# A change to a kernel

A Trainium2 kernel in raw Bass. Each change is traced through the code before it is run; then its result is given, and at the end why.

## The inputs

From the reference program:

~~~python
D_MODEL = 1024
BATCH = 1
SEQ = 256
DEPTH = 2
N_HEADS = 16
HEAD_DIM = D_MODEL // N_HEADS
Q_BLOCK = 128
POOL_WINDOWS = (2, 4, 8, 16)
N_POOL_GROUPS = len(POOL_WINDOWS)
POOL_CH = D_MODEL // N_POOL_GROUPS
N_EXPERTS = 32
N_EXPERT_GROUPS = 4
EXPERTS_PER_GROUP = N_EXPERTS // N_EXPERT_GROUPS
TOPK_GROUPS = 1
TOP_K = 2
D_FF_EXPERT = D_MODEL // 2
EXPERT_BLOCK = 256
N_MIXERS = 2
N_ATTN = (DEPTH + 1) // 2
N_POOL = DEPTH // 2
RMS_EPS = 1e-6
N_EVEN = (DEPTH + 1) // 2
N_ODD = DEPTH // 2
M_WIDTH = D_MODEL // 2
M_HEADS = 4
M_HEAD_DIM = M_WIDTH // M_HEADS
M_CONV = 4
QKV_BLOCK = 4
M_CHUNK = 64
S_WIDTH = D_MODEL // 2
S_GROUP = 16
S_GROUPS = S_WIDTH // S_GROUP
S_STATE = 64
DT_MIN = 1e-3
DT_MAX = 1e-1
IN_EVEN = 2 * M_WIDTH + S_WIDTH
MIX_EVEN = M_WIDTH + S_WIDTH
H_EXPAND = 128
H_HEADS = D_MODEL // H_EXPAND
H_WIDTH = H_HEADS * H_EXPAND
H_CHUNK = 64
IN_ODD = 4 * H_WIDTH
D_FF = -(-8 * D_MODEL // (3 * 256)) * 256
EPS = 1e-6
_drawn_inputs = setup_inputs
def setup_inputs(seed=0):
    out = dict(first_inputs(seed))
    for name, value in second_inputs(seed + 1).items():
        if name != "x":
            out[name + "_2"] = value
    return out
def setup_inputs(seed=0):
    import zlib
    import numpy as np
    out = dict(_drawn_inputs(seed))
    spreads = {}
    factors = {'ab_conv_b_2': 4.808,
     'ab_a_re_2': 200.0,
     'ab_b_glu_2': 27.221,
     'c_lb_raw_2': 7.749,
     'ab_a_im_2': 31.6,
     'ab_log_dt_2': 34.472,
     'ab_b_re_2': 43.696,
     'ab_b_im_2': 43.944,
     'ab_c_re_2': 43.12,
     'ab_c_im_2': 44.504}
    for name, (base, spread) in spreads.items():
        noise = np.random.default_rng([zlib.crc32(name.encode()), seed]).standard_normal(out[name].shape)
        drawn = base * np.exp(spread * noise) if base else spread * noise
        out[name] = __import__('jax').numpy.asarray(drawn.astype(out[name].dtype))
    for name, factor in factors.items():
        out[name] = (out[name] * factor).astype(out[name].dtype)
    return out
~~~

## The kernel

This version passes the check below. Parts that the changes do not touch are left out, as marked.

~~~python
from contextlib import ExitStack
import numpy as np
import concourse.bass as bass
from concourse import mybir
ALU = mybir.AluOpType
ACT = mybir.ActivationFunctionType
F32 = mybir.dt.float32
I32 = mybir.dt.int32
U32 = mybir.dt.uint32
AX = mybir.AxisListType
P = 128
D = 1024
S = 256
TT = S // P
KD = D // P
N_HEADS, HEAD_DIM = 16, 64
WINDOWS = (2, 4, 8, 16)
N_EXPERTS, N_GROUPS, D_FF = 32, 4, 512
GROUP = N_EXPERTS // N_GROUPS
SLOTS = 32
QUAD = P // SLOTS
FIRST_QUADS = N_EXPERTS // QUAD
MORE = 2 * S // SLOTS
QUADS = FIRST_QUADS + MORE // QUAD
M_WIDTH, M_HEADS, M_CONV = 512, 4, 4
M_DIM = M_WIDTH // M_HEADS
S_WIDTH, S_GROUPS, S_STATE, S_GROUP = 512, 32, 64, 16
S_PAIRS = S_GROUPS // 2
# ... lines 29 to 34 stand in the diff
def shape_constants():
    p = np.arange(P)[:, None]
    c = np.arange(P)[None, :]
# ... lines 38 to 43 stand in the diff
        "mask_ts": np.where(c > p, NEG, 0.0),
        "mask_st": np.where(p > c, NEG, 0.0),
        "iota": np.broadcast_to(c, (P, P)),
        "inverse_count": np.broadcast_to(
            np.stack([1.0 / np.minimum(t + 1, w) for w in WINDOWS]).reshape(1, -1), (P, 4 * S)),
# ... lines 49 to 56 stand in the diff
    at, where = 0, {}
    for name, a in parts.items():
        where[name] = (at, a.shape[1])
        at += a.shape[1]
    return np.concatenate([np.asarray(a, np.float32) for a in parts.values()], 1), where
CONSTANTS, CONSTANT_AT = shape_constants()
# ... lines 63 to 69 stand in the diff
        self.eng, self.sem, self.n = eng, sem, 0
    def __call__(self, ins):
        self.n += 1
        ins.then_inc(self.sem, 1)
        self.eng.wait_ge(self.sem, self.n)
        return ins
class WeightRing:
    def __init__(self, buffer, landed, used):
        self.buffer, self.landed, self.used = buffer, landed, used
        self.units = []
        self.landed_at = []
        self.total = [0] * RING
        self.next = 0
    def add(self, key, source, k, n, loads=1):
        slot = len(self.units) % RING
        self.total[slot] += 16 * loads
        self.units.append((key, source, k, n))
        self.landed_at.append(self.total[slot])
    def view(self, n, k, m):
        return self.buffer[:, n % RING, 0:k * m].rearrange("p (k m) -> p k m", k=k)
    def take(self, pe, key):
        n = self.next
        self.next += 1
        want, _, k, m = self.units[n]
        assert want == key, (want, key)
        pe.wait_ge(self.landed[n % RING], self.landed_at[n])
# ... lines 96 to 102 stand in the diff
        def sem(name):
            return ctx.enter_context(nc.semaphore(name))
        consts = sb("consts", [P, CONSTANTS.shape[1]])
        ring_buffer = sb("ring_buffer", [P, RING, UNIT])
        x = sb("x", [P, TT, D])
# ... lines 108 to 116 stand in the diff
        def const(name, rows=P):
            at, n = CONSTANT_AT[name]
            return consts[0:rows, at:at + n]
# ... lines 120 to 127 stand in the diff
            return cols[:, col_at[name] + i:col_at[name] + i + n]
        def carve():
            at = [0]
            def take(*shape, dt=F32):
                n = int(np.prod(shape))
                v = arena[:, at[0]:at[0] + n]
                at[0] += n
                assert at[0] <= 17 * 1024, at
                if dt is not F32:
                    v = v.bitcast(dt)
                names = "abcd"[:len(shape)]
                return v.rearrange(f"p ({' '.join(names)}) -> p {' '.join(names)}",
                                   **dict(zip(names, shape))) if len(shape) > 1 else v
            return take
        weights_landed = [sem(f"weights_landed{i}") for i in range(RING)]
        weights_used = sem("weights_used")
        stage_done = sem("stage_done")
        dve_step = sem("dve_step")
        ring = WeightRing(ring_buffer, weights_landed, weights_used)
        chain = {}
        uses = {"norm": 0, "turned norm": 0, "normed residual": 0}
# ... lines 149 to 154 stand in the diff
            for n, f in enumerate(programs[name]):
                if n:
                    eng.wait_ge(stage_done, 4 * n)
                if f is not None:
                    f(eng)
                eng.drain().then_inc(stage_done, 1)
        def release(pe):
            pe.drain().then_inc(weights_used, 1)
        def stream_units(first, last):
            def f(sp):
                for n in range(first, last):
                    _, source, k, m = ring.units[n]
                    if n >= RING:
                        sp.wait_ge(weights_used, n - RING + 1)
                    sp.dma_start(ring.view(n, k, m), source).then_inc(weights_landed[n % RING], 16)
            return f
        loaded = sem("loaded")
# ... lines 172 to 264 stand in the diff
            uses["turned norm"] += turn
            ssq, ms, rt, rstd = small[:, 0:2], small[:, 2:4], small[:, 4:6], small[:, 6:8]
            def act_(act):
                for t in range(TT):
# ... lines 269 to 274 stand in the diff
                        o, i = hT[:, k, :], ps[:, k // 2, (k % 2) * S:(k % 2 + 1) * S]
                        act.activation(o, i, ACT.Identity, scale=scale_cols[:, k:k + 1],
                                       bias=shift_cols[:, k:k + 1] if shift_cols is not None else 0.0)
            def dve_(dve):
                v = chain["dve"]
                dve.wait_ge(summed, TT * (u + 1))
                dve.tensor_scalar(ms, ssq, 1.0 / D, EPS, ALU.mult, ALU.add).then_inc(meaned, 1)
                dve.wait_ge(rooted, u + 1)
# ... lines 283 to 288 stand in the diff
                        o, i = hT[:, k, :], ps[:, k // 2, (k % 2) * S:(k % 2 + 1) * S]
                        if shift_cols is not None:
                            dve.tensor_scalar(o, i, scale_cols[:, k:k + 1], shift_cols[:, k:k + 1], ALU.mult, ALU.add)
# ... lines 292 to 297 stand in the diff
                for k in range(KD):
                    for t in range(TT):
                        ins = pe.transpose(ps[:, k // 2, (k % 2) * S + t * P:(k % 2) * S + (t + 1) * P],
                                           xn[:, t, k * P:(k + 1) * P], ident)
                    if k % 2:
                        ins.then_inc(turned, 1)
            stage(pe_, act_, dve_)
        def attention():
            w_in, w_o = A["attn_w_in"][0], A["attn_w_o"][0]
            n0 = len(ring.units)
# ... lines 308 to 317 stand in the diff
            probs = take(2, 2, S)
            probsT = take(2, 512)
# ... lines 320 to 326 left out
            bias_loaded = sem("attn_bias_loaded")
# ... lines 328 to 357 left out
            def take_projection(eng, n, copy):
                eng.wait_ge(p_ready, n + 1)
                if n < 16:
                    copy(qkT[:, n, :], ps[:, n % 8, 0:S]).then_inc(p_taken, 1)
                else:
                    c, t = divmod(n - 16, 2)
                    copy(v_tok[:, t, c * 512:(c + 1) * 512], ps[:, n % 8, :]).then_inc(p_taken, 1)
            def proj_dve(dve):
# ... lines 366 to 369 left out
                dve.wait_ge(bias_loaded, 16)
# ... lines 371 to 374 left out
            def proj_act(act):
                act.dma_start(fbias, A["attn_f_bias"].partition_broadcast(P).rearrange("p a h -> p (a h)")).then_inc(bias_loaded, 16)
# ... lines 377 to 393 left out
            def gate_pe(pe):
# ... lines 395 to 397 left out
                pe.matmul(ps[:, 0, 16:32], const("upto"), lf[:, 1, :], start=False, stop=True).then_inc(d, 1)
# ... lines 399 to 404 left out
            turned, copied, mixed, stored = sem("attn_turned"), sem("attn_copied"), sem("attn_mixed"), sem("attn_stored")
            N = 16
            def scores(pe, i):
                qt, pair = divmod(i, 8)
# ... lines 409 to 411 left out
                for j in range(2):
                    rows = slice(64 * j, 64 * j + 64)
                    bank = ps[:, 2 * (i % 2) + j, :]
# ... lines 415 to 420 left out
            def weigh(pe, i):
                qt, pair = divmod(i, 8)
# ... lines 423 to 425 left out
                for j in range(2):
                    for kt in range(qt + 1):
                        m = j * (qt + 1) + kt
                        ins = pe.transpose(ps[:, 4 + i % 2, m * P:(m + 1) * P], probs[:, i % 2, j, kt * P:(kt + 1) * P], ident)
                ins.then_inc(turned, 1)
# ... lines 431 to 443 stand in the diff
                for i in range(N + 2):
                    if i < N:
                        scores(pe, i)
                    if 1 <= i <= N:
# ... lines 448 to 453 stand in the diff
                    keys = (qt + 1) * P
                    act.wait_ge(biased, i + 1)
                    if i >= 2:
                        act.wait_ge(turned, i - 1)
                    for j in range(2):
                        act.activation(probs[:, i % 2, j, 0:keys], ps[:, 2 * (i % 2) + j, 0:keys], ACT.Exp,
# ... lines 460 to 465 stand in the diff
                        keys = (qt + 1) * P
                        dve.wait_ge(scored, i + 1)
# ... lines 468 to 486 left out
                        dve.tensor_copy(probsT[:, m % 2, 0:n], ps[:, 4 + m % 2, 0:n]).then_inc(copied, 1)
                    if 2 <= i:
# ... lines 489 to 495 stand in the diff
            ready = sem(f"{tag}_ready")
            scratch = xn
            def pe_(pe):
# ... lines 499 to 506 left out
            def dve_(dve):
                v = chain["dve"]
                for c in range(2):
                    for t in range(TT):
                        half = slice(512 * c, 512 * c + 512)
# ... lines 512 to 517 left out
        quad_signals = [sem("quad_" + n) for n in (
            "picked", "weighted", "w_turned", "w_copied", "g_ready", "u_ready", "silu_done", "prod_done", "xa_ready",
# ... lines 520 to 527 stand in the diff
            scores = take(TT, N_EXPERTS)
            sel = take(TT, N_EXPERTS)
# ... lines 530 to 533 left out
            group_f = take(TT)
            group_mask, penalty = take(TT, N_GROUPS), take(TT, N_GROUPS)
# ... lines 536 to 547 left out
            ended = take(MORE, N_EXPERTS)
# ... lines 549 to 559 left out
            def route_act(act):
                act.dma_start(router, A["router_w"].rearrange("(k p) e -> p k e", p=P)).then_inc(small_loaded, 16)
                act.dma_start(rbias, A["router_bias"].partition_broadcast(P)).then_inc(small_loaded, 16)
# ... lines 563 to 565 left out
            def route_pe(pe):
# ... lines 567 to 577 left out
                pe.matmul(ps[:, 1, 64:96], ones, member[:, 1, :], start=False, stop=True).then_inc(ranked, 1)
            def route_dve(dve):
# ... lines 580 to 590 left out
                for t in range(TT):
                    v(dve.max(top_group[:, t, :], group_score[:, t, :]))
# ... lines 593 to 599 stand in the diff
                    return a.rearrange("p t (g e) -> p t g e", g=N_GROUPS)
                wide = [P, TT, N_GROUPS, GROUP]
                v(dve.tensor_tensor(by_group(sel), by_group(sel), group_mask.unsqueeze(3).to_broadcast(wide), ALU.mult))
                v(dve.tensor_tensor(by_group(sel), by_group(sel), penalty.unsqueeze(3).to_broadcast(wide), ALU.add))
# ... lines 604 to 635 left out
                v(dve.tensor_tensor(slot_of, rank, first_slot.unsqueeze(1).to_broadcast(wide), ALU.add))
                v(dve.tensor_tensor(slot_of, slot_of, beyond, ALU.add))
                for t in range(TT):
                    for i in range(2):
# ... lines 640 to 646 stand in the diff
                dve.tensor_scalar(table[:, 0, :], block_expert, float(N_EXPERTS - 1), None, ALU.min)
                dve.tensor_scalar(quad_live[:, FIRST_QUADS:QUADS],
# ... lines 649 to 652 left out
            n0, UNITS = len(ring.units), 2 * RING
# ... lines 654 to 658 left out
            def load_experts(sp):
                def half(u, j, expert):
# ... lines 661 to 663 left out
                    rows = slice((phase % 2) * k * P, (phase % 2 + 1) * k * P)
                    source = w[bass.ds(expert, 1), rows, :].rearrange("a (k p) n -> p (a k) n", p=P)
                    return ring_buffer[:, (n0 + u) % RING, j * 2048:(j + 1) * 2048].rearrange("p (k n) -> p k n", k=k), source
                def load(u, j, i, expert, **cond):
                    if j == 0:
                        sp.wait_ge(weights_used, n0 + u - RING + 1 + UNITS * i)
                    to, source = half(u, j, expert)
                    sp.dma_start(to, source, **cond).then_inc(weights_landed[(n0 + u) % RING], 16)
# ... lines 672 to 675 left out
                sp.wait_ge(table_ready, r0)
                with sp.Fori(0, QUADS - FIRST_QUADS) as i:
                    quad_is_live = sp.value_load(quad_live[0:1, bass.ds(i + FIRST_QUADS, 1)], min_val=0, max_val=1)
                    with sp.If(quad_is_live > 0):
                        at = [bass.ds(QUAD * i + j, 1) for j in range(QUAD)]
# ... lines 681 to 686 left out
                    with sp.Else():
                        sp.wait_ge(weights_used, n0 + UNITS * FIRST_QUADS + UNITS * i)
                        for slot in range(RING):
                            sp.drain().then_inc(weights_landed[slot], 64)
# ... lines 691 to 696 left out
            def each_quad(eng, quad, signals, frees_units=False, steps=0):
                with eng.Fori(0, QUADS) as i:
# ... lines 699 to 701 left out
                    with eng.Else():
                        for s in signals:
                            eng.drain().then_inc(s, 1)
                        if frees_units:
                            for slot in range(RING):
                                eng.wait_ge(weights_landed[slot], base[slot] + 64 + 64 * i)
                            eng.drain().then_inc(weights_used, UNITS)
                        if steps:
                            eng.drain().then_inc(quad_step, steps)
            def gather(pe, n):
                for k in range(KD):
                    for t in range(TT):
                        ins = pe.matmul(ps[:, BXA + k // 4, (k % 4) * P:(k % 4 + 1) * P], xn[:, t, k * P:(k + 1) * P],
                                        pick[:, t, :], start=(t == 0), stop=(t == TT - 1))
                        if n is not None and k == 0 and t == 0:
                            ins.then_inc(weights_used, 1)
# ... lines 718 to 720 left out
            def quads_pe(pe):
# ... lines 722 to 730 left out
                def up(i, u0, bank, ready):
                    for phase in range(2):
                        halves = [w.rearrange("p (k n) -> p k n", k=4) for h in range(2) for w in unit(i, u0 + 2 * phase + h)]
                        for k in range(4):
                            for j in range(QUAD):
# ... lines 736 to 738 left out
                                if k == 3 and (j == 1 or j == 3 and phase == 0):
                                    ins.then_inc(weights_used, 1)
                                if u0 == 4 and phase == k == j == 0:
                                    ins.then_inc(weights_used, 1)
                    ins.then_inc(ready, 1)
                def quad(i):
# ... lines 745 to 762 left out
                    for phase in range(2):
                        halves = [w.rearrange("p (k n) -> p k n", k=2) for h in range(2) for w in unit(i, 8 + 2 * phase + h)]
                        for half, (bank, ready) in enumerate(((BU, ya_ready), (BG, yb_ready))):
                            for k in range(2):
                                for j in range(QUAD):
# ... lines 768 to 771 left out
                                    if half == k == 1 and (j == 1 or j == 3 and phase == 0):
                                        ins.then_inc(weights_used, 1)
                            if phase:
                                ins.then_inc(ready, 1)
                    for half, taken in enumerate((ya_taken, yb_taken)):
                        pe.wait_ge(taken, j0 + i + 2)
                        for t in range(TT):
                            ins = pe.matmul(ps[:, 2 * half + t, :], pick_wT[:, t, :], y[:, half * 512:(half + 1) * 512],
                                            start=False, stop=False, skip_group_check=True)
                            if half == 0 and t == 0:
                                ins.then_inc(weights_used, 1)
# ... lines 783 to 791 left out
            def quads_act(act):
# ... lines 793 to 798 left out
                def quad(i):
# ... lines 800 to 807 left out
                    act.copy(y[:, 0:512], ps[:, BU, :]).then_inc(ya_taken, 1)
                each_quad(act, quad, (silu_done, xb_taken, ya_taken))
            def quads_dve(dve):
                shape = [P, TT, P]
# ... lines 812 to 816 left out
                def build(count):
                    for n, a in enumerate((part, part2)):
                        step(dve.tensor_tensor(a, slot, dest[:, :, n:n + 1].to_broadcast(shape), ALU.is_equal), count + n + 1)
                    dve.tensor_tensor(pick, part, part2, ALU.add).then_inc(picked, 1)
                    for n, a in enumerate((part, part2)):
                        step(dve.tensor_tensor(a, a, gate[:, :, n:n + 1].to_broadcast(shape), ALU.mult), count + n + 3)
                    dve.tensor_tensor(pick_w, part, part2, ALU.add).then_inc(weighted, 1)
# ... lines 824 to 860 left out
        def pooling():
# ... lines 862 to 864 left out
            PAD = 16
# ... lines 866 to 869 left out
            def act_(act):
                act.dma_start(row_scale, A["pool_scale"][0].partition_broadcast(P)).then_inc(scale_loaded, 16)
            def pe_(pe):
# ... lines 873 to 881 left out
            def dve_(dve):
# ... lines 883 to 885 left out
                for g, window in enumerate(WINDOWS):
                    h = hT[:, 2 * g:2 * g + 2, :]
                    v(dve.tensor_copy(sums[0][:, :, PAD:], h))
                    step, at = 1, 0
                    while step < window:
                        v(dve.tensor_tensor(sums[1 - at][:, :, PAD:], sums[at][:, :, PAD:],
                                            sums[at][:, :, PAD - step:PAD + S - step], ALU.add))
                        step, at = 2 * step, 1 - at
# ... lines 894 to 896 left out
                    dve.tensor_tensor(pooledT[:, 2 * g:2 * g + 2, :], sums[at][:, :, PAD:], h, ALU.subtract).then_inc(pooled, 1)
# ... lines 898 to 908 left out
        def final_norm():
# ... lines 910 to 912 left out
            def act_(act):
                act.dma_start(row_gain, A["norm_final_g"].partition_broadcast(P)).then_inc(loaded_g, 16)
            def dve_(dve):
# ... lines 916 to 920 left out
        def normed_residual(ready, ready0, gain_row):
# ... lines 922 to 926 left out
            def act_(act):
                act.wait_ge(ready, ready0 + 4)
                act.dma_start(row_gain, gain_row.partition_broadcast(P)).then_inc(gain_loaded, 16)
                for half in range(2):
                    for t in range(TT):
                        act.activation(xn[:, t, 512 * half:512 * half + 512], ps[:, 2 * half + t, :], ACT.Square,
                                       accum_out=ssq[:, 2 * half + t:2 * half + t + 1]).then_inc(summed, 1)
                act.wait_ge(meaned, u + 1)
                act.activation(rt, ms, ACT.Sqrt).then_inc(rooted, 1)
            def dve_(dve):
# ... lines 937 to 939 left out
                dve.tensor_scalar(ms, ms, 1.0 / D, EPS, ALU.mult, ALU.add).then_inc(meaned, 1)
# ... lines 941 to 950 left out
        def project_out(tag, fT, gain_row):
            ready = sem(f"{tag}_ready")
            def pe_(pe):
# ... lines 954 to 961 left out
            act_, dve_ = normed_residual(ready, 0, gain_row)
            stage(pe_, act_, dve_)
        ffn_signals = [sem(f"ffn_{n}") for n in ("up_ready", "silu_done", "act_ready", "ready")]
        def feed_forward(layer):
            norm(col("norm_g_2", 32 * layer + 16, 8))
            w1, w3, w2 = A["ffn_w1_2"][layer], A["ffn_w3_2"][layer], A["ffn_w2_2"][layer]
            FT = F_FF // P
            chunks = [(c, min(512, F_FF - c)) for c in range(0, F_FF, 512)]
            rows = [(r, min(4, FT - r)) for r in range(0, FT, 4)]
            n0 = len(ring.units)
# ... lines 972 to 982 left out
            def pe_(pe):
                f = 0
                for c, n in chunks:
# ... lines 986 to 996 left out
                    pe.drain().then_inc(weights_used, 2)
# ... lines 998 to 1009 left out
            def act_(act):
                for f in range(FT):
                    act.wait_ge(up_ready, f0 + f + 1)
                    if f >= 2:
                        act.wait_ge(act_ready, f0 + f - 1)
                    act.activation(silu[:, f % 2, :], ps[:, f % 8, 0:S], ACT.Silu).then_inc(silu_done, 1)
                act_after(act)
            def dve_(dve):
# ... lines 1018 to 1027 left out
        def mixer_ab():
            norm(col("norm_g_2", 0, 8))
            n0 = len(ring.units)
# ... lines 1031 to 1040 left out
            PAD = M_CONV - 1
# ... lines 1042 to 1049 left out
            spread = take(3, 4, P)
# ... lines 1051 to 1074 left out
            def proj_dve(dve):
# ... lines 1076 to 1092 left out
                for n in range(3):
                    shape = [P, 4, 32, 4]
# ... lines 1095 to 1098 left out
            conv_done, qkv_ready, v_ready, taken_q, taken_v, gates_ready = (
# ... lines 1100 to 1103 left out
            def qkv_pe(pe):
                pe.wait_ge(conv_done, 1)
                for n in range(12):
# ... lines 1107 to 1109 left out
                    source = xcT[:, c, :] if which < 2 else xm[:, c, PAD:PAD + S]
# ... lines 1111 to 1221 left out
            def heads_dve(dve):
                v = chain["dve"]
                def finish(h):
                    dve.wait_ge(num_ready, h + 1)
                    o = ps[:, 4 + h % 2, :].rearrange("p (t n) -> p t n", t=TT)
                    d, r = den[:, h, :, 0], den[:, h, :, 1]
                    v(dve.tensor_copy(r, o[:, :, M_DIM]))
                    v(dve.scalar_tensor_tensor(out=d, in0=r, scalar=-1.0, in1=r, op0=ALU.mult, op1=ALU.max))
                    v(dve.tensor_tensor(d, d, m_tok[:, :, h], ALU.max))
                    v(dve.reciprocal(r, d))
                    for t in range(TT):
                        ins = dve.tensor_scalar(h_tok[:, t, h, :], o[:, t, 0:M_DIM], r[:, t:t + 1], None, ALU.mult)
                    ins.then_inc(num_taken, 1)
# ... lines 1235 to 1294 left out
            c_wide = sinT[:, 0:4, :].rearrange("p (a b) s -> p a (b s)", a=2)
# ... lines 1296 to 1298 left out
            R = S_PAIRS
# ... lines 1300 to 1321 left out
            def s5_dve(dve):
# ... lines 1323 to 1355 left out
                shape = [P, R, S_GROUP]
# ... lines 1357 to 1366 left out
                        v(dve.tensor_scalar(wide[:, :, g, :], bb[:, n], const("half")[:, g:g + 1], None, ALU.mult))
# ... lines 1368 to 1384 left out
                while m < S:
                    shape = [P, R, m]
# ... lines 1387 to 1419 left out
            def quarter_pe(pe):
                def states(c):
                    if c:
                        pe.wait_ge(bu_taken, c)
                    for q in range(4):
                        rows = slice(32 * q, 32 * q + 32)
# ... lines 1426 to 1487 left out
            def glu_act(act):
                for n in range(4):
                    act.wait_ge(glu_ready, n + 1)
                    act.activation(sig[:, n, :], ps[:, n, 0:S], ACT.Sigmoid, bias=col("ab_b_glu_2", n)).then_inc(sig_ready, 1)
# ... lines 1492 to 1500 left out
        def mixer_c():
            norm(col("norm_g_2", 32, 8))
            n0 = len(ring.units)
# ... lines 1504 to 1509 left out
            qT, kT, v_tok, gT, b = (take(8, S), take(8, S), take(TT, D), take(8, S), take(8, S))
# ... lines 1511 to 1546 left out
            def proj_act(act):
# ... lines 1548 to 1550 left out
                for n in by_act:
                    kind, i = tiles[n]
# ... lines 1553 to 1555 left out
            def proj_dve(dve):
# ... lines 1557 to 1574 left out
                for n in by_dve:
                    _, i = tiles[n]
                    dve.wait_ge(ready, n + 1)
                    c, t = divmod(i, 2)
                    dve.tensor_copy(v_tok[:, t, c * 512:(c + 1) * 512], ps[:, n % 8, :]).then_inc(taken_d, 1)
# ... lines 1580 to 1623 left out
            def heads_pe(pe):
# ... lines 1625 to 1635 left out
                def second(h):
# ... lines 1637 to 1640 left out
                    for c, (bank, at) in enumerate(((4, 0), (5, 0), (4, P))):
                        rows = slice(64 * (c % 2), 64 * (c % 2) + 64)
# ... lines 1643 to 1663 left out
            def heads_act(act):
                for h in range(8):
# ... lines 1666 to 1668 left out
                    act.copy(k_tok[:, h % 2], ps[:, h % 2, 0:S].rearrange("p (t c) -> p t c", t=TT)).then_inc(k_taken, 1)
# ... lines 1670 to 1680 left out
            def heads_dve(dve):
                v = chain["dve"]
                def finish(h):
                    dve.wait_ge(o_summed, h + 1)
                    dve.tensor_copy(xn[:, :, h * P:(h + 1) * P], ps[:, 6 + h % 2, 0:S].rearrange("p (t c) -> p t c", t=TT))\
                        .then_inc(o_taken, 1)
# ... lines 1687 to 1707 left out
            def out_dve(dve):
# ... lines 1709 to 1712 left out
                for t in range(TT):
                    o = xn[:, t, :].rearrange("p (h c) -> p h c", h=8)
                    dve.tensor_tensor(o, o, rstd[:, t, :].unsqueeze(2).to_broadcast([P, 8, P]), ALU.mult).then_inc(o_scaled, 1)
                for bank in range(4):
                    dve.wait_ge(oT_ready, bank + 1)
# ... lines 1718 to 1722 left out
            def out_pe(pe):
                pe.wait_ge(o_scaled, 2)
                for k in range(KD):
                    for t in range(TT):
                        ins = pe.transpose(ps[:, k // 2, (k % 2) * S + t * P:(k % 2) * S + (t + 1) * P],
                                           xn[:, t, k * P:(k + 1) * P], ident)
                    if k % 2:
# ... lines 1730 to 1745 stand in the diff
            elif name == "final":
                final_norm()
            elif name == "mixer_ab":
                mixer_ab()
            elif name == "ffn0":
                feed_forward(0)
            elif name == "mixer_c":
# ... lines 1753 to 1758 stand in the diff
        @block.sync
        def _(sp):
            for step in stream:
                step(sp)
            sp.wait_ge(stage_done, 4 * n_stages)
            sp.dma_start(out[0].rearrange("(t p) d -> p t d", p=P), x[:, :, :]).then_inc(out_written, 16)
            sp.wait_ge(out_written, 16)
        @block.tensor
        def _(pe):
            run_stages("pe", pe)
        @block.scalar
        def _(act):
            run_stages("act", act)
        @block.vector
        def _(dve):
# ... lines 1774 to 1776 left out
        def _(pool):
            run_stages("pool", pool)
STAGES = ["layer0", "moe0", "layer1", "moe1", "final", "mixer_ab", "ffn0", "mixer_c", "ffn1"]
INPUTS = [
    "x", "c", "norm_mix_g", "norm_ffn_g", "ada_w", "ada_b", "attn_w_in", "attn_f_bias", "attn_w_o", "pool_w",
    "pool_scale", "router_w", "router_bias", "exp_w1", "exp_w3", "exp_w2", "norm_final_g", "norm_g_2",
    "ab_w_in_2", "ab_conv_w_2", "ab_conv_b_2", "ab_wq_2", "ab_wk_2", "ab_wv_2", "ab_w_if_2", "ab_b_if_2",
    "ab_mh_gain_2", "ab_skip_2", "ab_a_re_2", "ab_a_im_2", "ab_log_dt_2", "ab_b_re_2", "ab_b_im_2",
# ... lines 1785 to 1802 stand in the diff
~~~

## The check

Each version is built for the chip and then run in the instruction-level simulator with its race detector on. The run must end, and the outputs must be finite and agree with the reference within bounds. A version can fail by a data race, a semaphore race, a deadlock, NaN or inf, wrong values, a read of memory that it has not written, or a refusal by the build. The simulator fills memory that was never written with NaN and refuses most reads of bytes that still belong to an earlier tile.

## Change 1, to the kernel above

~~~diff
--- before.py
+++ after.py
@@ -29,6 +29,7 @@
 H_HEADS, H_CHUNK = 8, 64
 F_FF = 2816
 EPS = 1e-6
+STAGE_NAMES = []
 NEG = -1e30
 UNIT = 4096
 RING = 6
@@ -38,6 +39,7 @@
     t = np.arange(S)
     parts = {
         "ident": np.eye(P),
+        "chunk_rows": np.arange(P)[:, None] % (P // 4) == np.arange(12),
         "ones": np.ones((P, P)),
         "upto": (p <= c),
         "before": (p < c),
@@ -49,8 +51,6 @@
         "quads": (np.repeat(np.arange(32), 4)[None, :] == p // 4),
         "half": (np.arange(2)[None, :] == p // 64),
         "odd16": (np.arange(2)[None, :] == (p // 16) % 2),
-        "iota4": np.broadcast_to(np.arange(4), (P, 4)),
-        "iota16": np.broadcast_to(np.arange(MORE), (P, MORE)),
         "restart": np.broadcast_to((t % H_CHUNK != 0), (P, S)),
         "bits_chunk": ((p // H_CHUNK == c // H_CHUNK) & (p <= c)),
     }
@@ -63,7 +63,7 @@
 VECTORS = [
     ("norm_mix_g", 16), ("norm_ffn_g", 16), ("c", 8), ("ab_conv_w_2", 16), ("ab_conv_b_2", 4),
     ("ab_mh_gain_2", 4), ("ab_skip_2", 4), ("ab_d_2", 4), ("ab_b_glu_2", 4), ("c_g_gain_2", 8),
-    ("c_lb_raw_2", 16), ("norm_g_2", 64),
+    ("c_lb_raw_2", 16), ("norm_g_2", 64), ("ada_b", 96),
 ]
 class Chain:
     def __init__(self, eng, sem):
@@ -96,7 +96,7 @@
         return self.view(n, k, m)
 def columns(w, c0, n):
     return w[:, c0:c0 + n].rearrange("(k p) n -> p k n", p=P)
-def build_program(nc, A, out):
+def build_program(nc, A, out, stages, probe):
     with ExitStack() as ctx:
         def sb(name, shape, dt=F32):
             return ctx.enter_context(nc.sbuf_tensor(name, shape, dt))
@@ -108,9 +108,9 @@
         xn = sb("xn", [P, TT, D])
         hT = sb("hT", [P, KD, S])
         arena = sb("arena", [P, 17 * 1024])
-        cols = sb("cols", [P, 256])
-        mod = sb("mod", [P, 6, KD])
-        gain = sb("gain", [P, 2, KD])
+        cols = sb("cols", [P, 3 * P])
+        mod = sb("mod", [P, 2, 6, KD])
+        gain = sb("gain", [P, 2, 2, KD])
         gates = sb("gates", [P, 2, D])
         small = sb("small", [P, 64])
         ps = ctx.enter_context(nc.psum_tensor("ps", [P, 8, 512], F32))
@@ -120,8 +120,8 @@
         ident, ones = const("ident"), const("ones")
         col_at, n = {}, 0
         for name, rows in VECTORS:
-            if name == "norm_g_2":
-                n = P
+            if n % P + rows > P:
+                n += P - n % P
             col_at[name] = n
             n += rows
         def col(name, i, n=1):
@@ -149,6 +149,7 @@
         programs = {"pe": [], "act": [], "dve": [], "pool": []}
         stream = []
         def stage(pe=None, act=None, dve=None, pool=None):
+            STAGE_NAMES.append(next(f for f in (pe, act, dve) if f).__qualname__.split(".")[-3])
             for name, f in (("pe", pe), ("act", act), ("dve", dve), ("pool", pool)):
                 programs[name].append(f)
         def run_stages(name, eng):
@@ -172,93 +173,91 @@
         rows_turned, cols_ready = sem("rows_turned"), sem("cols_ready")
         rows_cleared = sem("rows_cleared")
         take = carve()
-        vector_rows = take(2, P)
-        n_loads = 2 + len(VECTORS)
-        def start_act(act):
-            act.wait_ge(rows_cleared, 1)
-            act.dma_start(consts[:, :], A["consts"]).then_inc(loaded, 16)
-            act.dma_start(x[:, :, :], A["x"][0].rearrange("(t p) d -> p t d", p=P)).then_inc(loaded, 16)
-            for name, rows in VECTORS:
+        vector_rows = take(3, P)
+        def load_vectors(eng, names):
+            for name, rows in names:
                 a = A[name]
                 flat = a.rearrange(" ".join("abcd"[:len(a.shape)]) + " -> (" + " ".join("abcd"[:len(a.shape)]) + ")")
                 at = col_at[name]
-                act.dma_start(vector_rows[at % P:at % P + rows, at // P, :],
+                eng.dma_start(vector_rows[at % P:at % P + rows, at // P, :],
                               flat.rearrange("(r n) -> r n", n=P)).then_inc(loaded, 16)
+        half = len(VECTORS) // 2
+        n_loads = 2 + len(VECTORS)
+        def start_sp(sp):
+            sp.dma_start(consts[:, :], A["consts"]).then_inc(loaded, 16)
+            sp.wait_ge(rows_cleared, 1)
+            load_vectors(sp, VECTORS[:half])
+        stream.append(start_sp)
+        def start_act(act):
+            act.dma_start(x[:, :, :], A["x"][0].rearrange("(t p) d -> p t d", p=P)).then_inc(loaded, 16)
+            act.wait_ge(rows_cleared, 1)
+            load_vectors(act, VECTORS[half:])
             act.wait_ge(cols_ready, 1)
             act.activation(col("c", 0, 8), col("c", 0, 8), ACT.Silu)
         def start_pe(pe):
             pe.wait_ge(loaded, 16 * n_loads)
-            for j in range(2):
+            for j in range(3):
                 pe.transpose(ps[:, 0, j * P:(j + 1) * P], vector_rows[:, j, :], ident).then_inc(rows_turned, 1)
         def start_dve(dve):
-            v = chain["dve"]
             dve.memset(vector_rows[:, :, :], 0.0).then_inc(rows_cleared, 1)
-            dve.wait_ge(rows_turned, 2)
-            dve.tensor_copy(cols[:, :], ps[:, 0, 0:2 * P]).then_inc(cols_ready, 1)
+            dve.wait_ge(rows_turned, 3)
+            dve.tensor_copy(cols[:, :], ps[:, 0, 0:3 * P]).then_inc(cols_ready, 1)
         stage(start_pe, start_act, start_dve)
-        conditioning_signals = [sem(f"cond_{n}") for n in ("row_ready", "row_taken", "cols_turned", "c_ready", "bias_loaded")]
+        c_spread, mod_summed, mod_rows_copied, mod_turned, gates_ready = (
+            sem(f"cond_{n}") for n in ("c_spread", "mod_summed", "mod_rows_copied", "mod_turned", "gates_ready"))
+        CHUNKS = 12
+        def conditioning_steps(layer, take, bank):
+            n0 = len(ring.units)
+            for n in range(CHUNKS):
+                ring.add(("ada", layer, n), columns(A["ada_w"][layer], 512 * n, 512), KD, 512)
+            stream.append(stream_units(n0, len(ring.units)))
+            WIDE = P // 4
+            spread_c = take(KD, 2 * WIDE)
+            rows = take(512)
+            def spread(dve):
+                v = chain["dve"]
+                v(dve.memset(spread_c, 0.0))
+                dve.tensor_copy(spread_c[:, :, WIDE - 1], col("c", 0, 8)).then_inc(c_spread, 1)
+            def chunk(pe, n):
+                w = ring.take(pe, ("ada", layer, n))
+                if n == 0:
+                    pe.wait_ge(c_spread, layer + 1)
+                for k in range(KD):
+                    g = k % 4
+                    ins = pe.matmul(ps[g * WIDE:(g + 1) * WIDE, bank, :], spread_c[:, k, WIDE - 1 - n:2 * WIDE - 1 - n], w[:, k, :],
+                                    start=(n == 0 and k < 4), stop=(n == CHUNKS - 1 and k >= 4), skip_group_check=True)
+                release(pe)
+            def turn(pe):
+                pe.drain().then_inc(mod_summed, 1)
+                pe.wait_ge(mod_rows_copied, layer + 1)
+                for j in range(4):
+                    ins = pe.matmul(ps[:, bank, CHUNKS * j:CHUNKS * (j + 1)], rows[:, j * P:(j + 1) * P], const("chunk_rows"),
+                                    start=True, stop=True)
+                ins.then_inc(mod_turned, 1)
+            def finish(dve):
+                v = chain["dve"]
+                dve.wait_ge(mod_summed, layer + 1)
+                dve.tensor_copy(rows, ps[:, bank, :]).then_inc(mod_rows_copied, 1)
+                dve.wait_ge(mod_turned, layer + 1)
+                v(dve.tensor_tensor(mod[:, layer].rearrange("p i k -> p (i k)").rearrange("p (n j) -> p n j", j=4),
+                                    ps[:, bank, 0:4 * CHUNKS].rearrange("p (j n) -> p n j", j=4),
+                                    col("ada_b", 48 * layer, 48).rearrange("p (n j) -> p n j", j=4), ALU.add))
+                for j, name in enumerate(("norm_mix_g", "norm_ffn_g")):
+                    dve.scalar_tensor_tensor(out=gain[:, layer, j, :], in0=mod[:, layer, 3 * j + 1, :], scalar=1.0,
+                                             in1=col(name, 8 * layer, 8), op0=ALU.add, op1=ALU.mult)
+            return spread, chunk, turn, finish
         def conditioning(layer):
-            n0 = len(ring.units)
-            for c in range(12):
-                ring.add(("ada", layer, c), columns(A["ada_w"][layer], 512 * c, 512), KD, 512)
-            stream.append(stream_units(n0, len(ring.units)))
-            row_ready, row_taken, cols_turned, c_ready, bias_loaded = conditioning_signals
-            chunks0, turns0 = 12 * layer, 8 * layer
-            take = carve()
-            c_wide = take(KD, P)
-            bias_rows = take(512)
-            rows = take(2, 512)
-            def turn(pe, c, m):
-                pe.wait_ge(row_taken, chunks0 + c + 1)
-                for j in range(4):
-                    ins = pe.matmul(ps[:, 4, 4 * m + j:4 * m + j + 1], rows[:, m % 2, j * P:(j + 1) * P],
-                                    ident[:, 0:1], start=True, stop=True)
-                ins.then_inc(cols_turned, 1)
-            def act_(act):
-                act.dma_start(bias_rows[0:12, :], A["ada_b"][layer].rearrange("(c n) -> c n", n=512)).then_inc(bias_loaded, 16)
+            spread, chunk, turn, finish = conditioning_steps(layer, carve(), 0)
             def pe_(pe):
-                m = 0
-                pe.wait_ge(c_ready, layer + 1)
-                pe.wait_ge(bias_loaded, 16 * (layer + 1))
-                for c in range(12):
-                    w = ring.take(pe, ("ada", layer, c))
-                    if c >= 2:
-                        pe.wait_ge(row_taken, chunks0 + c - 1)
-                    bank = ps[:, c % 2, :]
-                    for k in range(KD):
-                        ins = pe.matmul(bank, c_wide[:, k, :], w[:, k, :], start=(k == 0), stop=False)
-                    ins.then_inc(weights_used, 1)
-                    pe.matmul(bank, ident[0:12, c:c + 1].to_broadcast([12, P]), bias_rows[0:12, :],
-                              start=False, stop=True).then_inc(row_ready, 1)
-                    if c >= 1 and (c - 1) % 6 < 4:
-                        turn(pe, c - 1, m)
-                        m += 1
+                for n in range(CHUNKS):
+                    chunk(pe, n)
+                turn(pe)
             def dve_(dve):
-                v = chain["dve"]
-                m = 0
-                for k in range(KD):
-                    ins = dve.tensor_scalar(c_wide[:, k, :], ones, col("c", k), None, ALU.mult)
-                ins.then_inc(c_ready, 1)
-                for c in range(12):
-                    dve.wait_ge(row_ready, chunks0 + c + 1)
-                    if c % 6 < 4:
-                        if m >= 2:
-                            dve.wait_ge(cols_turned, turns0 + m - 1)
-                        dve.tensor_copy(rows[:, m % 2, :], ps[:, c % 2, :]).then_inc(row_taken, 1)
-                        m += 1
-                    else:
-                        g = gates[:, c // 6, :]
-                        dve.tensor_copy(g[:, (c % 2) * 512:(c % 2 + 1) * 512], ps[:, c % 2, :]).then_inc(row_taken, 1)
-                dve.wait_ge(cols_turned, turns0 + 8)
-                for j, (i, source) in enumerate(((0, 0), (1, 8), (3, 16), (4, 24))):
-                    ins = dve.tensor_copy(mod[:, i, :], ps[:, 4, source:source + 8])
-                v(ins)
-                for j, name in enumerate(("norm_mix_g", "norm_ffn_g")):
-                    dve.scalar_tensor_tensor(out=gain[:, j, :], in0=mod[:, 3 * j + 1, :], scalar=1.0,
-                                             in1=col(name, 8 * layer, 8), op0=ALU.add, op1=ALU.mult)
-            stage(pe_, act_, dve_)
+                spread(dve)
+                finish(dve)
+            stage(pe_, None, dve_)
         norm_signals = [sem(f"norm_{n}") for n in ("summed", "meaned", "rooted", "scaled", "turned")]
-        def norm( scale_cols, shift_cols=None, turn=True):
+        def norm(scale_cols, shift_cols=None, turn=True, gates_of=None):
             summed, meaned, rooted, scaled, turned = norm_signals
             u, turns = uses["norm"], uses["turned norm"]
             uses["norm"] += 1
@@ -269,6 +268,9 @@
                     act.activation(xn[:, t, :], x[:, t, :], ACT.Square, accum_out=ssq[:, t:t + 1]).then_inc(summed, 1)
                 act.wait_ge(meaned, u + 1)
                 act.activation(rt, ms, ACT.Sqrt).then_inc(rooted, 1)
+                if gates_of is not None:
+                    act.wait_ge(gates_ready, 2 * gates_of + 1)
+                    act.copy(gates[:, 0, :].rearrange("p (b n) -> p b n", b=2), ps[:, 4:6, :])
                 if turn:
                     for k in (2, 3, 6, 7):
                         act.wait_ge(turned, 4 * turns + k // 2 + 1)
@@ -283,6 +285,9 @@
                 v(dve.reciprocal(rstd, rt))
                 for t in range(TT):
                     dve.tensor_scalar(xn[:, t, :], x[:, t, :], rstd[:, t:t + 1], None, ALU.mult).then_inc(scaled, 1)
+                if gates_of is not None:
+                    dve.wait_ge(gates_ready, 2 * gates_of + 2)
+                    dve.tensor_copy(gates[:, 1, :].rearrange("p (b n) -> p b n", b=2), ps[:, 6:8, :])
                 if turn:
                     for k in (0, 1, 4, 5):
                         dve.wait_ge(turned, 4 * turns + k // 2 + 1)
@@ -292,6 +297,13 @@
                         else:
                             dve.tensor_scalar(o, i, scale_cols[:, k:k + 1], None, ALU.mult)
             def pe_(pe):
+                if gates_of is not None:
+                    for g in range(2):
+                        for k in range(KD):
+                            ins = pe.matmul(ps[:, 4 + 2 * g + k // 4, (k % 4) * P:(k % 4 + 1) * P],
+                                            mod[:, gates_of, 3 * g + 2, k:k + 1].to_broadcast([P, P]), ident,
+                                            start=True, stop=True)
+                        ins.then_inc(gates_ready, 1)
                 if not turn:
                     return
                 pe.wait_ge(scaled, TT * (u + 1))
@@ -308,10 +320,13 @@
             for c in range(6):
                 ring.add(("attn_in", c), columns(w_in, 512 * c, 512), KD, 512)
             ring.add(("attn_f",), columns(w_in, 3 * D, N_HEADS), KD, N_HEADS)
+            stream.append(stream_units(n0, len(ring.units)))
+            take = carve()
+            spread_c, condition_chunk, condition_turn, condition_finish = conditioning_steps(1, take, 7)
+            n0 = len(ring.units)
             for c in range(2):
                 ring.add(("attn_out", c), columns(w_o, 512 * c, 512), KD, 512)
             stream.append(stream_units(n0, len(ring.units)))
-            take = carve()
             qkT = take(16, S)
             v_tok = take(TT, D)
             oT = take(KD, S)
@@ -431,13 +446,13 @@
             def mix(pe, i):
                 qt, pair = divmod(i, 8)
                 pe.wait_ge(copied, i + 1)
-                if i >= 2:
-                    pe.wait_ge(stored, i - 1)
+                if i >= 1:
+                    pe.wait_ge(stored, i)
                 for j in range(2):
                     h = 2 * pair + j
                     for kt in range(qt + 1):
                         m = j * (qt + 1) + kt
-                        ins = pe.matmul(ps[64 * j:64 * j + 64, 6 + i % 2, 0:P], v_tok[:, kt, h * 64:(h + 1) * 64],
+                        ins = pe.matmul(ps[64 * j:64 * j + 64, 6, 0:P], v_tok[:, kt, h * 64:(h + 1) * 64],
                                         probsT[:, i % 2, m * P:(m + 1) * P], start=(kt == 0), stop=(kt == qt))
                 ins.then_inc(mixed, 1)
             def heads_pe(pe):
@@ -448,6 +463,9 @@
                         weigh(pe, i - 1)
                     if 2 <= i:
                         mix(pe, i - 2)
+                    if 1 <= i <= CHUNKS:
+                        condition_chunk(pe, i - 1)
+                condition_turn(pe)
             def heads_act(act):
                 for i in range(N):
                     qt, pair = divmod(i, 8)
@@ -460,6 +478,7 @@
                                        scale=0.125, bias=nb[:, i, j:j + 1], accum_out=rs[:, i, j:j + 1]).then_inc(exped, 1)
             def heads_dve(dve):
                 v = chain["dve"]
+                spread_c(dve)
                 for i in range(N + 2):
                     if i < N:
                         qt, pair = divmod(i, 8)
@@ -489,7 +508,8 @@
                         m = i - 2
                         qt, pair = divmod(m, 8)
                         dve.wait_ge(mixed, m + 1)
-                        dve.tensor_copy(oT[:, pair, qt * P:(qt + 1) * P], ps[:, 6 + m % 2, 0:P]).then_inc(stored, 1)
+                        dve.tensor_copy(oT[:, pair, qt * P:(qt + 1) * P], ps[:, 6, 0:P]).then_inc(stored, 1)
+                condition_finish(dve)
             stage(heads_pe, heads_act, heads_dve)
             gated_output("attn_out", oT, gates[:, 0, :])
         def gated_output(tag, fT, gate):
@@ -520,8 +540,8 @@
             "xb_ready", "xa_taken", "xb_taken", "p_turned", "p_copied", "ya_ready", "yb_ready", "ya_taken", "yb_taken",
             "combined", "step")]
         def experts(layer):
-            norm(gain[:, 1, :], mod[:, 3, :])
-            G, H = gain[:, 1, :], mod[:, 3, :]
+            norm(gain[:, layer, 1, :], mod[:, layer, 3, :])
+            G, H = gain[:, layer, 1, :], mod[:, layer, 3, :]
             take = carve()
             router = take(KD, N_EXPERTS)
             rbias = take(N_EXPERTS)
@@ -593,7 +613,7 @@
                     v(dve.max_index(group_at[:, t, :], top_group[:, t, :], group_score[:, t, :]))
                 v(dve.tensor_copy(group_f, group_at[:, :, 0]))
                 for t in range(TT):
-                    ins = dve.tensor_scalar(group_mask[:, t, :], const("iota4"), group_f[:, t:t + 1], None, ALU.is_equal)
+                    ins = dve.tensor_scalar(group_mask[:, t, :], const("iota")[:, 0:4], group_f[:, t:t + 1], None, ALU.is_equal)
                 v(ins)
                 v(dve.tensor_scalar(penalty, group_mask, -NEG, NEG, ALU.mult, ALU.add))
                 def by_group(a):
@@ -640,7 +660,7 @@
                         v(dve.tensor_tensor_reduce(junk, hot[:, t, i, :], slot_of[:, t, :], 1.0, 0.0, ALU.mult, ALU.add,
                                                    dest[:, t, i:i + 1]))
                 shape = [P, MORE, N_EXPERTS]
-                v(dve.tensor_tensor(ended, const("iota16").unsqueeze(2).to_broadcast(shape),
+                v(dve.tensor_tensor(ended, const("iota")[:, 0:MORE].unsqueeze(2).to_broadcast(shape),
                                     more_end.unsqueeze(1).to_broadcast(shape), ALU.is_ge))
                 v(dve.tensor_reduce(block_expert, ended, AX.X, ALU.add))
                 v(dve.memset(quad_live, 1))
@@ -1730,16 +1750,15 @@
                         ins.then_inc(oT_ready, 1)
             stage(out_pe, out_act, out_dve)
             project_out("c_out", hT, A["norm_g_2"][1, 1])
-        for name in STAGES:
+        for name in stages:
             if name == "layer0":
                 conditioning(0)
-                norm(gain[:, 0, :], mod[:, 0, :])
+                norm(gain[:, 0, 0, :], mod[:, 0, 0, :], gates_of=0)
                 attention()
             elif name == "moe0":
                 experts(0)
             elif name == "layer1":
-                conditioning(1)
-                norm(gain[:, 0, :], mod[:, 0, :])
+                norm(gain[:, 1, 0, :], mod[:, 1, 0, :], gates_of=1)
                 pooling()
             elif name == "moe1":
                 experts(1)
@@ -1753,6 +1772,12 @@
                 mixer_c()
             elif name == "ffn1":
                 feed_forward(1)
+            elif name == "cond0":
+                conditioning(0)
+                norm(gain[:, 0, 0, :], mod[:, 0, 0, :], gates_of=0)
+            elif name == "cond1":
+                conditioning(1)
+                norm(gain[:, 1, 0, :], mod[:, 1, 0, :], gates_of=1)
         out_written = sem("out_written")
         n_stages = len(programs["pe"])
         block = ctx.enter_context(nc.Block())
@@ -1785,18 +1810,23 @@
     "ab_c_re_2", "ab_c_im_2", "ab_d_2", "ab_w_glu_2", "ab_b_glu_2", "ab_w_out_2", "c_w_in_2", "c_lb_raw_2",
     "c_g_gain_2", "c_w_out_2", "ffn_w1_2", "ffn_w3_2", "ffn_w2_2",
 ]
-def kernel(**inputs):
+def build(inputs, stages=STAGES, override=None, probes=()):
     import concourse.bacc as bacc
-    from concourse.bass_utils import run_bass_kernel_spmd
     nc = bacc.Bacc("TRN2", target_bir_lowering=False, num_devices=1)
     arrays, aps = {}, {}
     for name in INPUTS:
         a = np.ascontiguousarray(inputs[name])
+        if override is not None and name in override:
+            a = np.ascontiguousarray(override[name])
         arrays[f"in_{name}"] = a
         aps[name] = nc.dram_tensor(f"in_{name}", a.shape, mybir.dt.from_np(a.dtype), kind="ExternalInput").ap()
     arrays["in_consts"] = CONSTANTS
-    aps["consts"] = nc.dram_tensor("in_consts", CONSTANTS.shape, mybir.dt.float32, kind="ExternalInput").ap()
-    out = nc.dram_tensor("out", (1, S, D), mybir.dt.float32, kind="ExternalOutput").ap()
-    build_program(nc, aps, out)
+    aps["consts"] = nc.dram_tensor("in_consts", CONSTANTS.shape, F32, kind="ExternalInput").ap()
+    out = nc.dram_tensor("out", (1, S, D), F32, kind="ExternalOutput").ap()
+    build_program(nc, aps, out, stages, probes)
+    return nc, arrays, ["out"]
+def kernel(**inputs):
+    from concourse.bass_utils import run_bass_kernel_spmd
+    nc, arrays, _ = build(inputs)
     r = run_bass_kernel_spmd(nc, [arrays], core_ids=[0])
     return r.results[0]["out"]
~~~

### Trace

1. The diff, in order.
- Constants: adds `chunk_rows` [128,12]; drops `iota4` and `iota16`; adds the list `STAGE_NAMES`.
- `VECTORS`: adds `ada_b` (96 rows). `cols` grows to 384 columns, `mod` to [P,2,6,8], `gain` to [P,2,2,8]. `col_at` pads at multiples of 128.
- Start: SP loads consts and 6 vectors, ACT loads x and 7; three transposes go to bank 0.
- `conditioning_steps`: arena `spread_c` (512 columns) and `rows` (512), one PSUM bank, semaphores `c_spread`, `mod_summed`, `mod_rows_copied`, `mod_turned`.
- `norm`: optional gate broadcast through banks 4-7, semaphore `gates_ready`.
- `attention`: layer 1's conditioning runs inside heads on bank 7; `mix` keeps only bank 6.
- `experts` and the stage list index `mod` and `gain` by layer; iota slices replace the old constants; `build` is split from `kernel`.

2. SBUF, in bytes per partition.
- Constants: ident, ones, upto, before, two masks and iota are 7*128 = 896 columns. Adding inverse_count 1024, quads 32, half 2, odd16 2, restart 256, bits_chunk 128 and chunk_rows 12 gives 2352, or 9408 bytes.
- Ring 6*4096*4 = 98304; x, xn, hT and gates 4*8192 = 32768; arena 69632; cols 1536; mod 384; gain 128; small 256.
- The sum is 212416. The Trainium skill's SBUF page gives 224 KiB less a 16 KiB descriptor scratch, about 208 KiB, or 212992. The margin is 576 bytes: tight, but it fits.

3. Vector columns. The first eleven entries sum to 100. `norm_g_2`: 100+64 > 128, so n=128, ending at 192. `ada_b`: 192%128=64 and 64+96 > 128, so n=256, ending at 352 <= 384. No vector crosses a 128-row plane, and the memset of all `vector_rows` supplies the unused rows.

4. Start semaphores. Can `loaded` be met early with two queues incrementing it? `n_loads` = 2+13 = 15 and PE waits for 240, which is every increment. Both vector loaders wait `rows_cleared`, set by the DVE memset, which waits on nothing. PE increments `rows_turned` three times and DVE waits for 3. ACT's Silu waits `cols_ready`. Later readers of x and consts come after PE's wait and the stage barrier.

5. Chunk arithmetic. `spread_c` holds c at column 31 of 64. For n=0 the slice is 31:63, so c is at row 0. For n=6 it is 25:57, row 6; for n=11 it is 20:52, row 11. Each output is `ps[g * WIDE:(g + 1) * WIDE, bank, :]`, 32 rows at 0/32/64/96, which are legal column tiles.
- k=0..3 with n=0 carry start, one per quadrant. Does one start clear another group's bits? The PSUM page measures the cleared region as the bank times the quadrants written, so each g clears only its own. k=4..7 and all later n accumulate; other rows gain zero. All 128 rows and 512 columns are written at n=0, so the copy to `rows` meets no unwritten data.
- DVE orders memset before the column copy by `v(...)`; PE waits `c_spread` at layer+1.

6. `turn` and `finish`. PE's drain raises `mod_summed`; DVE copies the bank and raises `mod_rows_copied`; only then does PE write columns 0:48 of that bank. Four start matmuls share the bank, but none accumulates, and clearing bits keeps data. The result at (j,n) sums rows n, n+32, n+64, n+96, which are the four partial sums of chunk n.
- The view `p (j n) -> p n j` matches index 4n+j = 8i+k. Bias comes from `col("ada_b", 48 * layer, 48)`. The add has one PSUM input. `v` closes it before `gain` reads `mod`.

7. Ring order. Units are now ada0 (0-11), attn_in (12-17), attn_f (18), ada1 (19-30), attn_out (31-32). PE consumes projection and gate, then 12 chunks in heads, then attn_out, and the adds follow that order. The stream steps are appended in order too. Each chunk frees one unit after a drain. The expert code's `n0` is 33 instead of 21; both are 3 modulo 6, and its waits use `n0`. Layer 1 has the same total as before.

8. Heads with one mix bank. `mix(0)` waits copied 1 only; `mix(1)` adds stored 1; `mix(15)` waits stored 15. Can this form a cycle? PE trip 3 (mix 1) needs stored 1, done in DVE trip 2 after mixed 1, which PE produces in trip 2. DVE trip 2's other work needs scores 2 and weigh 1, which PE issued in trip 2 before `mix(0)`. A middle trip i=9: `mix(7)` needs stored 7, from DVE trip 8, needing mixed 7 from PE trip 8. The chain always points back a trip. The last, i=17, needs stored 15 from DVE trip 16. No cycle.
- Bank 6 is overwritten only after DVE's stored increment. `probsT` reuse is still covered: copying m=i-1 follows the DVE wait for `mix(i-3)` in trip i-1.

9. Bank 7 in heads. Scores take 0-3, weigh 4-5, mix 6, so chunk accumulation has bank 7 alone. It is opened at i=1 and closed at i=12; starts in other banks cannot clear it. Projection's use of bank 7 is behind the stage barrier. `condition_turn` waits for `mod_rows_copied` 2; DVE reaches it after its trip 17, needing mixed 16, which PE has already issued.

10. Arena in attention. `spread_c` and `rows` come from the same `take` as qkT onward, so they do not alias. Printed takes sum to 1024+4096+2048+2048+1024+1024 = 11264 of 17408; lines 320-326 are left out and the total cannot be formed.

11. Gates in `norm`. `mod[:, gates_of, 3 * g + 2, k:k + 1].to_broadcast([P, P])` against `ident` yields mod[n] on every row; indices 2 and 5 match the old chunks 4-5 and 10-11. PE raises `gates_ready` to 1 then 2 for layer 0, 3 then 4 for layer 1; ACT waits 1 or 3 and reads banks 4-5, DVE waits 2 or 4 and reads 6-7. PE meanwhile writes 6-7 or 0-3, never a bank being read. PE issues these before waiting `scaled`, so DVE cannot starve. `mod` was written in an earlier stage, ended by drains. Overwriting `gates` for layer 1 falls after the expert stages of layer 0.

12. Removed and renamed. `conditioning_signals` leaves with its only users. Iota columns 0:4 and 0:16 hold the same values as the dropped constants. `__qualname__.split(".")[-3]` on `build_program.<locals>.start_pe` gives `build_program`, so it indexes legally. `conditioning` passes None for ACT; `run_stages` still drains it.

13. Weighing. No printed line yields a fault. The riskiest new access is the bank 7 accumulation interleaved with attention, closed by its private bank and by `pe.drain().then_inc(mod_summed, 1)` before DVE's read. What remains is the 576-byte SBUF margin and the unseen arena takes. The forecast is a pass.

Verdict before the run: it passes the check (chance of passing: 84 in 100).

### Result

The version passed the check.

## Why change 1 passed

A near version deadlocked:

~~~text
DeadlockException: Deadlock detected!
simulate(): machine quiescent with 46 timeline(s) still parked — deadlock:
  core 0 I-1788: parked on SemWait { wait: SyncWait { sync_type: semaphore, id: 115, ant_name: Some("cond_mod_rows_copied"), wait_mode: sem_ge_imm, wait_value: Some(2), wait_reg: None }, receive_overhead_ns: 29 }
  core 0 I-190: parked on SemWait { wait: SyncWait { sync_type: semaphore, id: 106, ant_name: Some("weights_used"), wait_mode: sem_ge_reg, wait_value: None, wait_reg: Some("SP_tmp_187") }, receive_overhead_ns: 0 }
[cut]
~~~

From that version to this one (the hunks that bear on the fault; 2 others are left out):

~~~diff
--- before.py
+++ after.py
@@ -227,14 +227,12 @@
                     ins = pe.matmul(ps[g * WIDE:(g + 1) * WIDE, bank, :], spread_c[:, k, WIDE - 1 - n:2 * WIDE - 1 - n], w[:, k, :],
                                     start=(n == 0 and k < 4), stop=(n == CHUNKS - 1 and k >= 4), skip_group_check=True)
-                if n == CHUNKS - 1:
-                    release(pe)
-                    pe.drain().then_inc(mod_summed, 1)
-                    pe.wait_ge(mod_rows_copied, layer + 1)
-                    for j in range(4):
-                        ins = pe.matmul(ps[:, bank, CHUNKS * j:CHUNKS * (j + 1)], rows[:, j * P:(j + 1) * P], const("chunk_rows"),
-                                        start=True, stop=True)
-                    ins.then_inc(mod_turned, 1)
-                else:
-                    release(pe)
+                release(pe)
+            def turn(pe):
+                pe.drain().then_inc(mod_summed, 1)
+                pe.wait_ge(mod_rows_copied, layer + 1)
+                for j in range(4):
+                    ins = pe.matmul(ps[:, bank, CHUNKS * j:CHUNKS * (j + 1)], rows[:, j * P:(j + 1) * P], const("chunk_rows"),
+                                    start=True, stop=True)
+                ins.then_inc(mod_turned, 1)
             def finish(dve):
                 v = chain["dve"]
@@ -467,4 +466,5 @@
                     if 1 <= i <= CHUNKS:
                         condition_chunk(pe, i - 1)
+                condition_turn(pe)
             def heads_act(act):
                 for i in range(N):
~~~

The change could most easily have broken in the cross-engine handshake that ends layer 1's conditioning inside the attention heads. PE's `turn` waits on `mod_rows_copied`, and only DVE's `finish` increments it. `heads_dve` calls `condition_finish(dve)` after its whole `for i in range(N + 2)` loop.

The line that keeps it right is `condition_turn(pe)`, placed after the matching PE loop. By then PE has issued every score, weigh and mix that DVE must consume before `finish`.

The near version had the same wait inside `chunk` under `if n == CHUNKS - 1`, so PE met it in trip 12, through `condition_chunk(pe, 11)`. The printed `dve.wait_ge(scored, i + 1)` asks for 14 in DVE trip 13, and `scores(pe, 13)` stands behind PE's wait. DVE never reaches `finish`.

The message shows I-1788 parked on `cond_mod_rows_copied` with value 2, which is `layer + 1` for layer 1. DVE's own wait is cut off. I-190, on `weights_used`, is likely downstream in the expert loads. Layer 0 was safe either way, since its `dve_` calls `finish` straight after `spread`.

The rule comes from the code: an in-order engine must not wait for an increment that its partner makes only after consuming this engine's later work.

On a chip. No chip run of this version is shown, and a pass in the simulator leaves that open.

The trace in hindsight. The forecast was right. Step 9 decided it: `condition_turn` is reached with all mixes issued, so DVE can finish trip 17 and raise `mod_rows_copied` to 2. Step 8 supplies the rest, the trip-by-trip check that the single mix bank forms no cycle.

Step 2 miscounts the constants: `np.repeat(np.arange(32), 4)` has 128 entries, so `quads` is 128 columns wide, not 32. The constants are then 2448 columns or 9792 bytes, the SBUF sum is 212800, and the margin is smaller than the 576 that steps 2 and 13 give; the conclusion that it fits still holds. Step 13 names bank 7's accumulation as the riskiest access; the near version broke at the handshake that step 9 closes in one sentence.

The pass settles the SBUF fit that step 2 claims, and the arena total that step 10 left open because takes are left out. The `probsT` order in step 8 rests partly on left-out DVE lines, and the expert loads' use of `n0` in step 7 rests partly on other left-out lines.

To carry over. When side work with a two-way handshake is interleaved into two engines' loops, find the trip in which each engine waits and check that the partner reaches its increment without needing anything the waiting engine issues later.
